# A change to a kernel

A Trainium2 kernel in Tile for eight cores. Each change is traced through the code before it is run; then its result is given, and at the end why.

## The inputs

From the reference program:

~~~python
D_MODEL = 2048
BATCH = 1
SEQ = 256
DEPTH = 2
HEAD_DIM = 128
N_MIX_HEADS = D_MODEL // HEAD_DIM
A_HEADS = 3 * N_MIX_HEADS // 4
A_WIDTH = A_HEADS * HEAD_DIM
B_GROUPS = N_MIX_HEADS - A_HEADS
B_GROUP_DIM = HEAD_DIM
B_WIDTH = B_GROUPS * B_GROUP_DIM
EVEN_IN_WIDTH = 3 * A_WIDTH + B_WIDTH
DILATED_CONFIGS = ((128, 1), (512, 4), (2048, 16))
C_HEADS = D_MODEL // (2 * HEAD_DIM)
C_QK_WIDTH = C_HEADS * 2 * HEAD_DIM
C_V_DIM = 2 * HEAD_DIM
ODD_IN_WIDTH = 2 * C_QK_WIDTH + C_HEADS * C_V_DIM
D_FF = 4 * D_MODEL
NUM_BUCKETS = 32
MAX_DISTANCE = 1024
BIAS_HEADS = A_HEADS + C_HEADS
Q_BLOCK = 128
NORM_EPS = 1e-6
NEG_INF = -1e30
N_EVEN = (DEPTH + 1) // 2
N_ODD = DEPTH // 2
kernel_name = "hybrid_dilated_fourier_diffattn_encoder"
_drawn_inputs = setup_float32
def setup_float32(seed: int = 0) -> dict:
    key = jax.random.key(0)
    ks = jax.random.split(key, 20)
    f32 = jnp.float32
    nrm = lambda k, shape, s: jax.random.normal(k, shape, f32) * s
    return {
        'x': nrm(ks[0], (BATCH, SEQ, D_MODEL), 1.0),
        'norm_mix_g': 1.0 + nrm(ks[1], (DEPTH, D_MODEL), 0.02),
        'norm_ffn_g': 1.0 + nrm(ks[2], (DEPTH, D_MODEL), 0.02),
        'norm_final_g': 1.0 + nrm(ks[3], (D_MODEL,), 0.02),
        'rel_bias_table': nrm(ks[4], (NUM_BUCKETS, BIAS_HEADS), 0.3),
        'w_in_even': nrm(ks[5], (N_EVEN, D_MODEL, EVEN_IN_WIDTH), D_MODEL ** -0.5),
        'w_fnet': nrm(ks[6], (N_EVEN, B_GROUPS, B_GROUP_DIM, B_GROUP_DIM), B_GROUP_DIM ** -0.5),
        'w_out_even': nrm(ks[7], (N_EVEN, D_MODEL, D_MODEL), D_MODEL ** -0.5),
        'w_qkv_odd': nrm(ks[8], (N_ODD, D_MODEL, ODD_IN_WIDTH), D_MODEL ** -0.5),
        'lambda_q1': nrm(ks[9], (N_ODD, HEAD_DIM), 0.1),
        'lambda_k1': nrm(ks[10], (N_ODD, HEAD_DIM), 0.1),
        'lambda_q2': nrm(ks[11], (N_ODD, HEAD_DIM), 0.1),
        'lambda_k2': nrm(ks[12], (N_ODD, HEAD_DIM), 0.1),
        'subln_g': 1.0 + nrm(ks[13], (N_ODD, C_V_DIM), 0.02),
        'w_out_odd': nrm(ks[14], (N_ODD, D_MODEL, D_MODEL), D_MODEL ** -0.5),
        'w_ff1': nrm(ks[15], (DEPTH, D_MODEL, D_FF), D_MODEL ** -0.5),
        'w_ff2': nrm(ks[16], (DEPTH, D_FF, D_MODEL), 0.5 * D_FF ** -0.5),
    }
def setup_float32(seed=0):
    import zlib
    import numpy as np
    out = dict(_drawn_inputs(seed))
    spreads = {}
    factors = {'norm_mix_g': 3.287,
     'norm_ffn_g': 3.589,
     'norm_final_g': 8.68,
     'lambda_q1': 3.092,
     'subln_g': 35.814,
     'lambda_q2': 3.531}
    for name, (base, spread) in spreads.items():
        noise = np.random.default_rng([zlib.crc32(name.encode()), seed]).standard_normal(out[name].shape)
        drawn = base * np.exp(spread * noise) if base else spread * noise
        out[name] = __import__('jax').numpy.asarray(drawn.astype(out[name].dtype))
    for name, factor in factors.items():
        out[name] = (out[name] * factor).astype(out[name].dtype)
    return out
def setup_inputs():
    return {k: jnp.asarray(v).astype(jnp.bfloat16) for k, v in setup_float32(0).items()}
~~~

## The kernel

This version passes the check below. Parts that the changes do not touch are left out, as marked.

~~~python
import math
import ml_dtypes
import numpy as np
import concourse.bass as bass
from concourse import mybir
BF = mybir.dt.bfloat16
F32 = mybir.dt.float32
HF = mybir.dt.float16
AF = mybir.ActivationFunctionType
OP = mybir.AluOpType
AX = mybir.AxisListType.X
D = 2048
EPS = 1e-6
GS = 16.0
FS = 4.0
# ... lines 16 to 19 left out
QSCALE = 1.0 / math.sqrt(128.0)
# ... lines 21 to 27 left out
def _bucket(rel):
    half, exact = 16, 8
    n = np.abs(rel)
    nf = np.maximum(n, 1).astype(np.float32)
    large = exact + (np.log(nf / np.float32(exact)) / np.float32(math.log(1024 / exact)) * np.float32(half - exact)).astype(np.int32)
    large = np.minimum(large, half - 1)
    return np.where(rel > 0, half, 0) + np.where(n < exact, n, large)
def _consts():
# ... lines 36 to 52 left out
    ident = np.eye(128)
    flip = np.eye(128)[::-1]
    big = np.concatenate([ident, cc, sc, cs, sn], axis=1).astype(np.float16)
    idfl = np.concatenate([ident, flip], axis=1).astype(bf)
    hsel = np.zeros((2, 128, 2), np.float32)
    hsel[0, :, 1] = 1.0
    hsel[1, :, 0] = 1.0
    return big, idfl, onehot.astype(bf), np.stack([lnc] * 12 + [0 * lnc] * 8).astype(np.float32), hsel
def kernel(tc, ins, outs):
# ... lines 62 to 67 left out
    hsel_d = nc.inline_tensor(hsel_np, name="hselc")
    x = ins["x"][0]
    w_in = ins["w_in_even"][0]
    w_qkv = ins["w_qkv_odd"][0]
    SYNC = mybir.DependencyInfo(mybir.DependencyClass.Sync, mybir.DependencyReason.DATA)
    from contextlib import ExitStack
    with ExitStack() as es:
# ... lines 75 to 89 stand in the diff
        nc.vector.memset(zer[:], 0.0)
        def mma(out, lhsT, rhs, start, stop):
            nc.tensor.matmul(out, lhsT, rhs, start=start, stop=stop, skip_group_check=True)
        bulk = []
        def bulk_dma(out, in_, depth=4):
            d = nc.sync.dma_start(out=out, in_=in_)
            if len(bulk) >= depth:
                tc.add_manual_dep(d.ins, bulk[-depth].ins.name, SYNC, reason="bulk depth")
            bulk.append(d)
            return d
        xs = A.tile([128, 2, 2048], BF, name="xs", tag="xs")
# ... lines 101 to 106 left out
        idfl = A.tile([128, 256], BF, name="idfl")
        nc.scalar.dma_start(out=idfl[:], in_=idfl_d[:])
        identb = idfl[:, 0:128]
        flip = idfl[:, 128:256]
        rows0 = A.tile([16, 128], BF, name="rows0")
# ... lines 112 to 114 left out
        tab = A.tile([32, 20], BF, name="tab")
        nc.gpsimd.dma_start(out=tab[:], in_=ins["rel_bias_table"][:])
        oneh = A.tile([32, 512], BF, name="oneh")
# ... lines 118 to 120 left out
        wq = [W.tile([128, 8, 256], BF, name=f"wq{i}", tag=f"wq{i}") for i in range(2)]
        wk = W.tile([128, 16, 256], BF, name="wk", tag="wk")
        wv = W.tile([128, 16, 256], BF, name="wv", tag="wv")
# ... lines 124 to 126 left out
        for j in range(4):
            ks = slice(j * 4, j * 4 + 4)
            bulk_dma(wq[j // 2][:, (j % 2) * 4:(j % 2) * 4 + 4, :], w_in_v[:, ks, bass.ds(colq, 256)], 5)
            bulk_dma(wk[:, ks, :], w_in_v[:, ks, bass.ds(col0 + 1536, 256)], 5)
            if j < 2:
                load_x(j + 2)
        for j in range(4):
            ks = slice(j * 4, j * 4 + 4)
            bulk_dma(wv[:, ks, :], w_in_v[:, ks, bass.ds(col0 + 3072, 256)], 4)
        gpid = nc.gpsimd.partition_id()
        gpf = nc.gpsimd.snap((gpid >> 2) & (gpid >> 1))
        big = A.tile([128, 1408], HF, name="big")
        bulk_dma(big[:], big_d[:])
        xo = A.tile([128, 2, 256], BF, name="xo")
        bulk_dma(xo[:], xv[:, :, bass.ds(pid * 256, 256)])
        ident = big[:, 0:128]
        ccos = big[:, 128:256]
        csin = big[:, 256:384]
        onesb = A.tile([128, 1], BF, name="onesb")
        nc.vector.memset(onesb[:], 1.0)
        identf = A.tile([128, 128], F32, name="identf")
        onesf = A.tile([128, 128], F32, name="onesf")
        nc.vector.memset(onesf[:], 1.0)
        warm = bank()
# ... lines 151 to 153 left out
        nc.gpsimd.tensor_copy(identf[:], identb)
        rp0 = bank(BF)
        nc.tensor.transpose(rp0[:, 0:16], rows0[:], idfl[0:16, 0:16])
        nc.vector.tensor_scalar(gm0[:], rp0[:, 0:16], 1.0 / GS, None, op0=OP.mult)
        ssq0 = A.tile([128, 2], F32, name="ssq0")
        ssqp = A.tile([128, 2, 4], F32, name="ssqp")
        xT = A.tile([128, 16, 256], HF, name="xT")
        junk = A.tile([128, 512], BF, name="junk", tag="ojk")
        junk2 = A.tile([128, 512], BF, name="junk2")
        def transpose_x(kq):
            tps = [bank(BF), bank(BF)]
            for k in range(4):
                for t in range(2):
                    kk = kq * 4 + k
                    c0 = (k // 2) * 256 + t * 128
                    nc.tensor.transpose(tps[k % 2][:, c0:c0 + 128], xs[:, t, kk * 128:(kk + 1) * 128], identb)
            for k in range(4):
                kk = kq * 4 + k
                tp = tps[k % 2][:, (k // 2) * 256:(k // 2 + 1) * 256]
                if k % 2 == 0:
                    nc.vector.tensor_scalar(xT[:, kk, :], tp, gm0[:, kk:kk + 1], None, op0=OP.mult)
                else:
                    nc.scalar.activation(xT[:, kk, :], tp, AF.Copy, scale=gm0[:, kk:kk + 1])
        def ssq_x(kq):
# ... lines 178 to 184 stand in the diff
                for c, nm in enumerate("qk"):
                    for k in range(kq * 4, kq * 4 + 4):
                        w = wq[k // 8][:, k % 8, sl * 128:(sl + 1) * 128] if nm == "q" else wk[:, k, sl * 128:(sl + 1) * 128]
                        mma((b1, b2)[sl][:, c * 256:(c + 1) * 256], w, xT[:, k, :], k == 0 and c == 0, k == 15)
        def proj_v(kq):
            for t in range(2):
                for k in range(kq * 4, kq * 4 + 4):
                    nc.tensor.matmul(bv[t][:, 0:256], xT[:, k, t * 128:(t + 1) * 128], wv[:, k, :], start=(k == 0), stop=(k == 15))
        toep = A.tile([128, 3, 384], BF, name="toep")
        epsg = A.tile([128, 1], F32, name="epsg")
        nc.vector.memset(epsg[:], EPS / (GS * GS))
        eps1 = A.tile([128, 1], F32, name="eps1")
        nc.vector.memset(eps1[:], EPS)
        def bias_tables():
            fps = bank()
            nc.tensor.matmul(fps[0:20, :], tab[:], oneh[:], start=True, stop=True)
            fsb = A.tile([20, 512], BF, name="fsb")
            nc.vector.tensor_tensor(fsb[:], fps[0:20, :], lnc[:], op=OP.add)
            fd = DP.tile([20, 512], BF, name="fd")
# ... lines 204 to 206 left out
            nc.gpsimd.dma_start(out=toep[:, 0:2], in_=src)
            fa = fd[bass.ds(gpid + 12, 1), 0:1]
            src = bass.AP(tensor=fa.tensor, offset=fa.offset, ap=[[1, 128], [1, 384]])
            nc.gpsimd.dma_start(out=toep[:, 2], in_=src)
        transpose_x(0)
        ssq_x(0)
# ... lines 213 to 244 stand in the diff
        rows = A.tile([14, 128], BF, name="rows")
        nc.gpsimd.dma_start(out=rows[0:2, :], in_=ins["norm_ffn_g"][0, bass.ds(gpid * 256, 256)].rearrange("(k p) -> k p", p=128))
        nc.gpsimd.dma_start(out=rows[2:4, :], in_=ins["norm_mix_g"][1, bass.ds(gpid * 256, 256)].rearrange("(k p) -> k p", p=128))
        nc.gpsimd.dma_start(out=rows[4:6, :], in_=ins["norm_ffn_g"][1, bass.ds(gpid * 256, 256)].rearrange("(k p) -> k p", p=128))
        nc.gpsimd.dma_start(out=rows[6:8, :], in_=ins["norm_final_g"][bass.ds(gpid * 256, 256)].rearrange("(k p) -> k p", p=128))
        nc.gpsimd.dma_start(out=rows[8:10, :], in_=ins["subln_g"][0].rearrange("(k p) -> k p", p=128))
        for i, nm in enumerate(("lambda_q1", "lambda_q2", "lambda_k1", "lambda_k2")):
            nc.gpsimd.dma_start(out=rows[10 + i:11 + i, :], in_=ins[nm][:])
        hsel = A.tile([128, 2], F32, name="hsel")
        nc.gpsimd.dma_start(out=hsel[:], in_=hsel_d[bass.ds(nc.s_assert_within(gpf, 0, 1), 1), :, :].rearrange("a p c -> p (a c)"))
        gfr = A.tile([128, 256], BF, name="gfr")
        nc.gpsimd.dma_start(out=gfr[:], in_=ins["norm_final_g"][bass.ds(gpid * 256, 256)].partition_broadcast(128))
        proj_qk(3)
        fw = bank()
# ... lines 259 to 261 left out
        wcs = A.tile([128, 512], HF, name="wcs")
        nc.scalar.activation(wcs[:], fw[:], AF.Copy, scale=math.sqrt(128.0) / math.sqrt(256.0 * 128.0))
        xres = A.tile([128, 2, 256], F32, name="xres")
        gc = A.tile([128, 14], F32, name="gc")
        nlam = A.tile([128, 1], F32, name="nlam")
        gsub = A.tile([128, 2], F32, name="gsub")
        def small_consts():
            rp = bank(BF)
            nc.tensor.transpose(rp[:, 0:14], rows[:], idfl[0:14, 0:14])
            nc.vector.tensor_copy(gc[:], rp[:, 0:14])
            nc.vector.tensor_scalar(gc[:, 0:8], gc[:, 0:8], 1.0 / GS, None, op0=OP.mult)
            lp = A.tile([128, 2], F32, name="lp")
            nc.vector.tensor_tensor(lp[:], gc[:, 10:12], gc[:, 12:14], op=OP.mult)
            lps = bank()
            nc.tensor.matmul(lps[:, 0:2], onesf[:], lp[:], start=True, stop=True)
            le = A.tile([128, 2], F32, name="le")
            nc.scalar.activation(le[:], lps[:, 0:2], AF.Exp)
            nc.vector.tensor_tensor(nlam[:], le[:, 1:2], le[:, 0:1], op=OP.subtract)
            nc.vector.tensor_scalar(nlam[:], nlam[:], -LAM_INIT, None, op0=OP.add)
            nc.vector.tensor_scalar(gsub[:], gc[:, 8:10], 1.0 - LAM_INIT, None, op0=OP.mult)
            rb = bank(BF)
            for cb in range(2):
                for t in range(2):
                    nc.tensor.transpose(rb[:, cb * 256 + t * 128:cb * 256 + (t + 1) * 128], xo[:, t, cb * 128:(cb + 1) * 128], identb)
            nc.vector.tensor_copy(xres[:].rearrange("p a b -> p (a b)"), rb[:, 0:512])
        def gather(out, in_, stream):
            with tc.collective(replica_groups=GROUPS, shared_outs=[out], sems=1, stream=stream) as cc:
                inc = cc.remote_dma_broadcast_einops(out, in_, remote_sem=cc.sems[0], repeat="R p f -> S p R f")
                cc.wait_inc(cc.sems[0], inc, acquire=[out])
        def alltoall(out, in_, stream):
            with tc.collective(replica_groups=GROUPS, shared_outs=[out], sems=1, stream=stream) as cc:
                inc = cc.remote_dma_broadcast_einops(out, in_, remote_sem=cc.sems[0], rearrange="R P S F -> S P R F")
                cc.wait_inc(cc.sems[0], inc, acquire=[out])
        def load_wout(name):
            w = W.tile([128, 16, 256], BF, name="wout", tag="wout")
# ... lines 297 to 300 left out
        def load_ff1(l):
            ts = {}
            v = ins["w_ff1"][l].rearrange("(r cb p) c -> cb p r c", cb=2, p=128)
            for cb in range(2):
                for j in range(8):
                    t = W.tile([128, 1024], BF, name=f"f1_{cb}_{j}", tag=f"f1_{cb}_{j}")
# ... lines 307 to 309 left out
        def load_ff2(l):
            ts = []
            v = ins["w_ff2"][l].rearrange("(k p) c -> p k c", p=128)
            for j in range(8):
                t = W.tile([128, 2048], BF, name=f"f2_{j}", tag=f"f2_{j}")
                for hf in range(2):
                    bulk_dma(t[:, hf * 1024:(hf + 1) * 1024], v[:, j, hf * 1024:(hf + 1) * 1024])
                ts.append(t)
            return ts
# ... lines 319 to 620 stand in the diff
            b = bank()
            for r in range(8):
                nc.tensor.matmul(b[:, 0:256], ident, rc[:, r, :], start=(r == 0), stop=(r == 7))
            xf = A.tile([128, 256], F32, name=f"xf{t}", tag=f"xf{t}")
            nc.vector.tensor_tensor(xf[:], b[:, 0:256], xtok[:, t, :], op=OP.add)
            st = A.tile([128, 129], F32, name=f"st{t}")
            fj = A.tile([128, 256], BF, name=f"fj{t}", tag="ojk")
            nc.scalar.activation(fj[:], xf[:], AF.Square, accum_out=st[:, 128:129])
            nc.vector.scalar_tensor_tensor(st[:, 0:128].bitcast(HF), xf[:], 1.0 / GS, gfr[:], op0=OP.mult, op1=OP.mult)
            gf = A.tile([128, 8, 129], F32, name=f"gf{t}", tag=f"gx{t}")
            gather(gf[:], st[:], "ab"[t])
            ss = A.tile([128, 1], F32, name=f"ssf{t}")
            nc.vector.tensor_reduce(ss[:], gf[:, :, 128:129].rearrange("p r o -> p (r o)"), axis=AX, op=OP.add)
            lg = A.tile([128, 1], F32, name=f"lgf{t}")
            nc.scalar.activation(lg[:], ss[:], AF.Ln, scale=1.0 / (D * GS * GS), bias=epsg[:])
            rf = A.tile([128, 1], F32, name=f"rf{t}")
            nc.scalar.activation(rf[:], lg[:], AF.Exp, scale=-0.5)
            for hf in range(2):
# ... lines 639 to 642 stand in the diff
~~~

## The check

Each version is built for the chip and then run in the instruction-level simulator with its race detector on. The run must end, and the outputs must be finite and agree with the reference within bounds. A version can fail by a data race, a semaphore race, a deadlock, NaN or inf, wrong values, a read of memory that it has not written, or a refusal by the build. The simulator fills memory that was never written with NaN and refuses most reads of bytes that still belong to an earlier tile. Tile gives a tile its slot at its first write; tiles of one tag take their slots in the order in which the code first writes them, while other ready work may be reordered; a deadlock over slots is found when the kernel is built.

## Change 1, to the kernel above

~~~diff
--- before.py
+++ after.py
@@ -75,15 +75,16 @@
         es.enter_context(nc.allow_non_contiguous_dma(reason="small loads"))
         W = es.enter_context(tc.sbuf_pool(name="W", bufs=1))
         A = es.enter_context(tc.sbuf_pool(name="A", bufs=1))
-        PP = es.enter_context(tc.psum_pool(name="P", bufs=4))
-        PA = es.enter_context(tc.psum_pool(name="PA", bufs=1))
+        PP = es.enter_context(tc.psum_pool(name="P", bufs=1))
         es.enter_context(tc.manual_schedule(engines={mybir.EngineType.PE}))
         DP = es.enter_context(tc.tile_pool(name="DR", bufs=1, space=bass.MemoryType.DRAM))
+        rot = [0]
+        def bk(i, dt=F32):
+            n = 512 if dt == F32 else 1024
+            return PP.tile([128, n], dt, name="bank", tag=f"b{i}")
         def bank(dt=F32):
-            n = 512 if dt == F32 else 1024
-            return PP.tile([128, n], dt, name="bank", tag="bank")
-        def accs():
-            return [PA.tile([128, 512], F32, name="acc", tag=f"acc{i}") for i in range(4)]
+            rot[0] = (rot[0] + 1) % 4
+            return bk(4 + rot[0], dt)
         head = ExitStack()
         head.enter_context(tc.manual_schedule(engines={mybir.EngineType.DVE, mybir.EngineType.Activation, mybir.EngineType.Pool}))
         zer = A.tile([128, 128], HF, name="zer")
@@ -178,7 +179,7 @@
             cs_ = slice(kq * 512, (kq + 1) * 512)
             nc.scalar.activation(junk[:], xs[:, 0, cs_], AF.Square, accum_out=ssqp[:, 0, kq:kq + 1])
             nc.vector.scalar_tensor_tensor(junk2[:], xs[:, 1, cs_], 1.0, xs[:, 1, cs_], op0=OP.mult, op1=OP.mult, accum_out=ssqp[:, 1, kq:kq + 1])
-        b1, b2, bv0, bv1_ = accs()
+        b1, b2, bv0, bv1_ = [bk(i) for i in range(4)]
         bv = (bv0, bv1_)
         def proj_qk(kq):
             for sl in range(2):
@@ -213,32 +214,31 @@
         transpose_x(1)
         bias_tables()
         ssq_x(1)
+        proj_qk(0)
         transpose_x(2)
         ssq_x(2)
+        proj_qk(1)
         transpose_x(3)
         ssq_x(3)
         nc.vector.tensor_reduce(ssq0[:].rearrange("p (t o) -> p t o", o=1), ssqp[:], axis=AX, op=OP.add)
-        proj_qk(0)
-        proj_qk(1)
-        def rstd_of(ssum, nm):
-            lg = A.tile([128, 2], F32, name="lg" + nm)
+        proj_qk(2)
+        def rstd_of(ssum, nm, n=2):
+            lg = A.tile([128, n], F32, name="lg" + nm)
             nc.scalar.activation(lg[:], ssum, AF.Ln, scale=1.0 / (D * GS * GS), bias=epsg[:])
-            r = A.tile([128, 2], F32, name="r" + nm)
+            r = A.tile([128, n], F32, name="r" + nm)
             nc.scalar.activation(r[:], lg[:], AF.Exp, scale=-0.5)
             return r
-        def rep_of(r, nm):
-            dg = A.tile([128, 2, 128], F32, name="dg" + nm, tag="dg")
-            for t in range(2):
+        def rep_of(r, nm, n=2):
+            dg = A.tile([128, n, 128], F32, name="dg" + nm, tag=f"dg{n}")
+            for t in range(n):
                 nc.vector.tensor_scalar(dg[:, t, :], identb, r[:, t:t + 1], None, op0=OP.mult)
             b = bank()
-            for t in range(2):
-                nc.tensor.matmul(b[:, t * 128:(t + 1) * 128], onesf[:], dg[:, t, :], start=True, stop=True)
-            R = A.tile([128, 256], F32, name="R" + nm, tag="Rrep")
-            nc.vector.tensor_copy(R[:], b[:, 0:256])
+            nc.tensor.matmul(b[:, 0:n * 128], onesf[:], dg[:].rearrange("p t c -> p (t c)"), start=True, stop=True)
+            R = A.tile([128, n * 128], F32, name="R" + nm, tag=f"R{n}" if n == 2 else "R" + nm[-1])
+            nc.vector.tensor_copy(R[:], b[:, 0:n * 128])
             return R
         r0 = rstd_of(ssq0[:], "0")
         R0 = rep_of(r0, "0")
-        proj_qk(2)
         head.close()
         wf = A.tile([128, 2, 128], BF, name="wf")
         nc.gpsimd.dma_start(out=wf[:], in_=ins["w_fnet"][0, bass.ds((gpid & 1) * 2, 2)].rearrange("g p c -> p g c"))
@@ -319,302 +319,293 @@
         wout0 = load_wout("w_out_even")
         ff1_0 = load_ff1(0)
         ff2_0 = load_ff2(0)
-        def logits(hd, qT, kT):
-            S = [bank(), bank()]
-            for t in range(2):
-                nc.tensor.matmul(S[t][:, 0:256], flip, toep[:, hd, 128 - t * 128:384 - t * 128], start=True, stop=False)
-                nc.tensor.matmul(S[t][:, 0:256], qT[:, t * 128:(t + 1) * 128], kT, start=False, stop=True)
-            return S
+        def logits(b, hd, t, q, k):
+            nc.tensor.matmul(b[:, 0:256], flip, toep[:, hd, 128 - t * 128:384 - t * 128], start=True, stop=False)
+            nc.tensor.matmul(b[:, 0:256], q, k, start=False, stop=True)
+            return b
         def softmax(S, nm, mul=None):
-            nm_ = A.tile([128, 2], F32, name="nm" + nm)
-            p = A.tile([128, 2, 256], HF, name="p" + nm)
-            s = A.tile([128, 2], F32, name="s" + nm)
-            rs = A.tile([128, 2], F32, name="rs" + nm)
-            dg = A.tile([128, 2, 128], HF, name="dgs" + nm)
-            for t in range(2):
-                nc.vector.tensor_reduce(nm_[:, t:t + 1], S[t][:, 0:256], axis=AX, op=OP.max, negate=True)
-            for t in range(2):
-                nc.scalar.activation(p[:, t, :], S[t][:, 0:256], AF.Exp, bias=nm_[:, t:t + 1], accum_out=s[:, t:t + 1])
-            for t in range(2):
-                nc.vector.reciprocal(rs[:, t:t + 1], s[:, t:t + 1])
-                if mul is None:
-                    nc.vector.tensor_scalar(dg[:, t, :], identb, rs[:, t:t + 1], None, op0=OP.mult)
-                else:
-                    nc.vector.tensor_scalar(dg[:, t, :], identb, rs[:, t:t + 1], mul, op0=OP.mult, op1=OP.mult)
+            mx = A.tile([128, 1], F32, name="mx" + nm)
+            p = A.tile([128, 256], HF, name="p" + nm)
+            sm = A.tile([128, 1], F32, name="sm" + nm)
+            rs = A.tile([128, 1], F32, name="rs" + nm)
+            dg = A.tile([128, 128], HF, name="sd" + nm)
+            nc.vector.tensor_reduce(mx[:], S[:, 0:256], axis=AX, op=OP.max, negate=True)
+            nc.scalar.activation(p[:], S[:, 0:256], AF.Exp, bias=mx[:], accum_out=sm[:])
+            nc.vector.reciprocal(rs[:], sm[:])
+            if mul is None:
+                nc.vector.tensor_scalar(dg[:], identb, rs[:], None, op0=OP.mult)
+            else:
+                nc.vector.tensor_scalar(dg[:], identb, rs[:], mul, op0=OP.mult, op1=OP.mult)
             return p, dg
-        def transpose_part(bs, p, dg, first=True, last=True):
+        def transpose_into(b, parts):
             for jb in range(2):
-                for t in range(2):
-                    mma(bs[jb][:, t * 128:(t + 1) * 128], p[:, t, jb * 128:(jb + 1) * 128], dg[:, t, :], first and t == 0, last)
-        def evac_pT(bs, nm):
-            pT = A.tile([128, 2, 256], HF, name="pT" + nm)
-            nc.vector.tensor_copy(pT[:, 0, :], bs[0][:, 0:256])
-            nc.scalar.copy(pT[:, 1, :], bs[1][:, 0:256])
-            return pT
-        def transposed(part, nm):
-            bs = [bank(), bank()]
-            transpose_part(bs, *part)
-            return evac_pT(bs, nm)
-        def qk_evac(b, R, nm):
-            q = A.tile([128, 256], HF, name="q" + nm)
-            k = A.tile([128, 256], HF, name="k" + nm)
-            nc.vector.scalar_tensor_tensor(q[:], b[:, 0:256], QSCALE, R[:], op0=OP.mult, op1=OP.mult)
-            nc.vector.tensor_tensor(k[:], b[:, 256:512], R[:], op=OP.mult)
-            return q, k
-        def v_evac(b, r, nm):
-            v = A.tile([128, 2, 256], HF, name="v" + nm)
-            nc.scalar.activation(v[:, 0, :], b[0][:, 0:256], AF.Copy, scale=r[:, 0:1])
-            nc.vector.tensor_scalar(v[:, 1, :], b[1][:, 0:256], r[:, 1:2], None, op0=OP.mult)
-            return v
-        q1, k1 = qk_evac(b1, R0, "a")
-        q2, k2 = qk_evac(b2, R0, "b")
+                for i, (p, dg) in enumerate(parts):
+                    nc.tensor.matmul(b[:, jb * 128:(jb + 1) * 128], p[:, jb * 128:(jb + 1) * 128], dg[:], start=(i == 0), stop=(i == len(parts) - 1))
+        def two(ap):
+            return ap.rearrange("p (a c) -> p a c", a=2)
+        def tok(t):
+            return slice(t * 128, (t + 1) * 128)
+        qs, ks_ = [], []
+        for sl, b in enumerate((b1, b2)):
+            q = A.tile([128, 256], HF, name=f"q0{sl}")
+            k = A.tile([128, 256], HF, name=f"k0{sl}")
+            nc.vector.scalar_tensor_tensor(q[:], b[:, 0:256], QSCALE, R0[:], op0=OP.mult, op1=OP.mult)
+            nc.vector.tensor_tensor(k[:], b[:, 256:512], R0[:], op=OP.mult)
+            qs.append(q)
+            ks_.append(k)
         proj_v(0)
-        S1 = logits(0, q1, k1[:])
-        p1, d1 = softmax(S1, "a")
-        S2 = logits(1, q2, k2[:])
-        p2, d2 = softmax(S2, "b")
+        sms = []
+        for sl in range(2):
+            Ss = [logits(bank(), sl, t, qs[sl][:, tok(t)], ks_[sl][:]) for t in range(2)]
+            sms.append([softmax(Ss[t], f"0{sl}{t}") for t in range(2)])
         proj_v(1)
         proj_v(2)
         fas = []
-        for i, q in enumerate((q1, q2)):
+        for i, q in enumerate(qs):
             fb = bank()
             for t in range(2):
-                nc.tensor.matmul(fb[:, t * 256:(t + 1) * 256], q[:, t * 128:(t + 1) * 128], wcs[:, i * 256:(i + 1) * 256], start=True, stop=True)
+                nc.tensor.matmul(fb[:, t * 256:(t + 1) * 256], q[:, tok(t)], wcs[:, i * 256:(i + 1) * 256], start=True, stop=True)
             fs = A.tile([128, 2, 256], HF, name=f"fas{i}")
             if i == 0:
                 nc.vector.tensor_copy(fs[:].rearrange("p a b -> p (a b)"), fb[:])
             else:
                 nc.scalar.copy(fs[:].rearrange("p a b -> p (a b)"), fb[:])
             fas.append(fs)
-        pT1 = transposed((p1, d1), "a")
-        pT2 = transposed((p2, d2), "b")
-        so = [A.tile([128, 256], HF, name=f"so{i}", tag=f"so{i}") for i in range(2)]
-        go = [A.tile([128, 8, 256], HF, name=f"go{i}", tag=f"go{i}") for i in range(2)]
+        pTs = []
+        for sl in range(2):
+            pT = A.tile([128, 2, 2, 128], HF, name=f"pT0{sl}")
+            for t in range(2):
+                b = bank()
+                transpose_into(b, [sms[sl][t]])
+                if t == 0:
+                    nc.vector.tensor_copy(pT[:, t].rearrange("p a b -> p (a b)"), b[:, 0:256])
+                else:
+                    nc.scalar.copy(pT[:, t].rearrange("p a b -> p (a b)"), b[:, 0:256])
+            pTs.append(pT)
         ob = bank()
         for sl in range(2):
             for i, (t, tr) in enumerate(((0, 0), (0, 1), (1, 0), (1, 1))):
                 off = 384 + tr * 512 + t * 256
                 nc.tensor.matmul(ob[:, sl * 256:(sl + 1) * 256], fas[sl][:, t, tr * 128:(tr + 1) * 128], big[:, off:off + 256], start=(i == 0), stop=(i == 3))
-        obs = A.tile([128, 512], F32, name="obs")
-        nc.vector.tensor_scalar(obs[:], ob[:], hsel[:, 0:1], None, op0=OP.mult)
+        obs = A.tile([128, 2, 2, 128], F32, name="obs")
+        nc.vector.tensor_scalar(obs[:].rearrange("p s t c -> p (s t c)"), ob[:], hsel[:, 0:1], None, op0=OP.mult)
         proj_v(3)
-        v0 = v_evac(bv, r0, "0")
-        for sl, pT in enumerate((pT1, pT2)):
+        v0 = A.tile([128, 2, 256], HF, name="v0")
+        nc.scalar.activation(v0[:, 0, :], bv[0][:, 0:256], AF.Copy, scale=r0[:, 0:1])
+        nc.vector.tensor_scalar(v0[:, 1, :], bv[1][:, 0:256], r0[:, 1:2], None, op0=OP.mult)
+        go = [A.tile([128, 8, 256], HF, name=f"go{i}", tag=f"go{i}") for i in range(2)]
+        for t in range(2):
             o = bank()
-            for jb in range(2):
-                nc.tensor.matmul(o[:, 0:256], v0[:, jb, sl * 128:(sl + 1) * 128], pT[:, jb, :], start=(jb == 0), stop=(jb == 1))
-            nc.vector.scalar_tensor_tensor(so[sl][:], o[:, 0:256], hsel[:, 1:2], obs[:, sl * 256:(sl + 1) * 256], op0=OP.mult, op1=OP.add)
-            gather(go[sl][:], so[sl][:], "ab"[sl])
+            for sl in range(2):
+                for jb in range(2):
+                    nc.tensor.matmul(o[:, tok(sl)], v0[:, jb, tok(sl)], pTs[sl][:, t, jb, :], start=(jb == 0), stop=(jb == 1))
+            so = A.tile([128, 256], HF, name=f"so{t}", tag=f"so{t}")
+            nc.vector.scalar_tensor_tensor(two(so[:]), two(o[:, 0:256]), hsel[:, 1:2], obs[:, :, t, :], op0=OP.mult, op1=OP.add)
+            gather(go[t][:], so[:], "ab"[t])
         small_consts()
         wq1v = w_qkv.rearrange("(r cb p) c -> cb p r c", cb=2, p=128)
         wqkv1 = {}
         def load_qkv1():
-            wqkv1["q"] = W.tile([128, 16, 256], BF, name="w1q", tag="wk")
-            wqkv1["k"] = W.tile([128, 16, 256], BF, name="w1k", tag="wv")
-            wqkv1["v", 0] = W.tile([128, 8, 256], BF, name="w1v0", tag="wq0")
-            wqkv1["v", 1] = W.tile([128, 8, 256], BF, name="w1v1", tag="wq1")
-            for cb in range(2):
-                for s3, nm in enumerate(("q", "k", "v")):
+            wqkv1["k"] = W.tile([128, 16, 256], BF, name="w1k", tag="wk")
+            wqkv1["q", 0] = W.tile([128, 8, 256], BF, name="w1q0", tag="wq0")
+            wqkv1["q", 1] = W.tile([128, 8, 256], BF, name="w1q1", tag="wq1")
+            wqkv1["v"] = W.tile([128, 16, 256], BF, name="w1v", tag="wv")
+            for s3, nm in ((1, "k"), (0, "q"), (2, "v")):
+                for cb in range(2):
                     for jh in range(2):
-                        if nm == "v":
-                            dst = wqkv1["v", cb][:, jh * 4:(jh + 1) * 4, :]
+                        if nm == "q":
+                            dst = wqkv1["q", cb][:, jh * 4:(jh + 1) * 4, :]
                         else:
                             dst = wqkv1[nm][:, cb * 8 + jh * 4:cb * 8 + (jh + 1) * 4, :]
                         bulk_dma(dst, wq1v[cb, :, jh * 4:(jh + 1) * 4, bass.ds(pid * 256 + s3 * 2048, 256)])
+        def wqkv(nm, kt):
+            return wqkv1["q", kt // 8][:, kt % 8, :] if nm == "q" else wqkv1[nm][:, kt, :]
         gx = [A.tile([128, 8, 256], HF, name=f"gx{i}", tag=f"gx{i}") for i in range(2)]
-        def scaled_residual(gcol, nm):
-            xg = A.tile([128, 2, 256], F32, name=f"xg{nm}", tag="xg")
+        def xt(t, kt):
+            return gx[t][:, kt % 8, tok(kt // 8)]
+        xg = A.tile([128, 2, 256], F32, name="xg")
+        def scaled_residual(gcol, t):
             for cb in range(2):
-                nc.vector.tensor_scalar(xg[:, cb, :], xres[:, cb, :], gc[:, gcol + cb:gcol + cb + 1], None, op0=OP.mult)
-            return xg
-        def residual(cb, ps, gcol, nm, xg):
-            g = gc[:, gcol + cb:gcol + cb + 1]
-            sx = A.tile([128, 256], HF, name=f"sx{nm}{cb}", tag=f"sx{cb}")
-            nc.vector.scalar_tensor_tensor(sx[:], ps, g, xg[:, cb, :], op0=OP.mult, op1=OP.add)
-            nc.vector.tensor_tensor(xres[:, cb, :], ps, xres[:, cb, :], op=OP.add)
-            sq = A.tile([128, 256], BF, name=f"sq{nm}{cb}", tag=f"sq{cb}")
-            nc.scalar.activation(sq[:], xres[:, cb, :], AF.Square)
-            return sx, sq
-        def ssq_mm(sqb, cb, sq):
+                nc.vector.tensor_scalar(xg[:, cb, tok(t)], xres[:, cb, tok(t)], gc[:, gcol + cb:gcol + cb + 1], None, op0=OP.mult)
+        def residual(t, b, gcol, ngcol, nm):
+            sx = A.tile([128, 256], HF, name=f"sx{nm}{t}", tag=f"sx{t}")
+            for cb in range(2):
+                nc.vector.scalar_tensor_tensor(sx[:, tok(cb)], b[:, tok(cb)], gc[:, gcol + cb:gcol + cb + 1], xg[:, cb, tok(t)], op0=OP.mult, op1=OP.add)
+            gather(gx[t][:], sx[:], "ab"[t])
+            nc.vector.tensor_tensor(xres[:, :, tok(t)], two(b[:, 0:256]), xres[:, :, tok(t)], op=OP.add)
+            sq = A.tile([128, 2, 128], BF, name=f"sq{nm}{t}", tag=f"sq{t}")
+            nc.scalar.activation(sq[:], xres[:, :, tok(t)], AF.Square)
+            if ngcol is not None:
+                scaled_residual(ngcol, t)
+            return sq
+        def stats(t, sq, nm):
+            b = bank()
+            for cb in range(2):
+                nc.tensor.matmul(b[:, 0:1], sq[:, cb, :], onesb[:], start=(cb == 0), stop=(cb == 1))
+            s1 = A.tile([128, 1], F32, name=f"s1{nm}{t}")
+            nc.vector.tensor_copy(s1[:], b[:, 0:1])
+            g1 = A.tile([128, 8, 1], F32, name=f"g1{nm}{t}")
+            gather(g1[:], s1[:], "cd"[t])
+            ss = A.tile([128, 1], F32, name=f"ss{nm}{t}")
+            nc.vector.tensor_reduce(ss[:], g1[:].rearrange("p r o -> p (r o)"), axis=AX, op=OP.add)
+            return rstd_of(ss[:], f"{nm}{t}", 1)
+        def out_proj(wo, gos, gcol, ngcol, nm):
+            sqs = []
             for t in range(2):
-                nc.tensor.matmul(sqb[:, cb * 2 + t:cb * 2 + t + 1], sq[:, t * 128:(t + 1) * 128], onesb[:], start=True, stop=True)
-        def ssq_gather(sqb, nm):
-            s4 = A.tile([128, 4], F32, name="s4" + nm)
-            nc.vector.tensor_copy(s4[:], sqb[:, 0:4])
-            g4 = A.tile([128, 8, 4], F32, name="g4" + nm)
-            gather(g4[:], s4[:], "s")
-            ss = A.tile([128, 2], F32, name="ss" + nm)
-            nc.vector.tensor_reduce(ss[:].rearrange("p (t o) -> p t o", o=1), g4[:].rearrange("p r (c t) -> p t (r c)", t=2), axis=AX, op=OP.add)
-            return rstd_of(ss[:], nm)
-        def reduce_sum(rc):
-            b = bank()
+                b = bank()
+                for cb in range(2):
+                    for kt in range(16):
+                        nc.tensor.matmul(b[:, tok(cb)], wo[:, kt, tok(cb)], gos[t][:, kt // 2, tok(kt % 2)], start=(kt == 0), stop=(kt == 15))
+                sqs.append(residual(t, b, gcol, ngcol, nm))
+            return sqs
+        def ff1(l, w1, sqs, nm, extra):
+            ffT = A.tile([128, 2, 8, 128], HF, name=f"ffT{l}", tag="ffT")
+            rr = [stats(0, sqs[0], nm), None]
             for t in range(2):
-                for r in range(8):
-                    nc.tensor.matmul(b[:, t * 128:(t + 1) * 128], rc[:, r, t * 128:(t + 1) * 128], ident, start=(r == 0), stop=(r == 7))
-            return b
-        def proj_and_ff1(l, wo, tiles, gcol, w1, nm, between):
-            xg = scaled_residual(gcol, nm)
-            banks = [bank(), bank()]
-            sqs = []
-            n = len(tiles)
-            for cb in range(2):
-                for i, (kt, ap) in enumerate(tiles):
-                    nc.tensor.matmul(banks[cb][:, 0:256], wo[:, kt, cb * 128:(cb + 1) * 128], ap, start=(i == 0), stop=(i == n - 1))
-                sx, sq = residual(cb, banks[cb][:, 0:256], gcol, nm, xg)
-                gather(gx[cb][:], sx[:], "ab"[cb])
-                sqs.append(sq)
-            sqb = bank()
-            for cb in range(2):
-                ssq_mm(sqb, cb, sqs[cb])
-            r = ssq_gather(sqb, nm)
-            fb = accs()
-            for cb in range(2):
-                for m in range(8):
-                    for j in range(8):
-                        mma(fb[m // 2][:, (m % 2) * 256:(m % 2 + 1) * 256], w1[cb, j][:, m * 128:(m + 1) * 128], gx[cb][:, j, :], cb == 0 and j == 0 and m % 2 == 0, cb == 1 and j == 7)
-                    if cb == 0 and m == 7:
-                        between()
-                        R = rep_of(r, "f" + nm)
-            ffT = A.tile([128, 8, 256], HF, name=f"ffT{l}", tag="ffT")
-            for i in range(4):
-                rl = A.tile([128, 512], F32, name=f"rl{l}{i}", tag=f"rl{i % 2}")
-                for z in range(2):
-                    zs = slice(z * 256, (z + 1) * 256)
-                    nc.vector.scalar_tensor_tensor(rl[:, zs], fb[i][:, zs], 0.0, R[:], op0=OP.max, op1=OP.mult)
-                nc.scalar.activation(ffT[:, 2 * i:2 * i + 2, :].rearrange("p a b -> p (a b)"), rl[:], AF.Square, scale=1.0 / FS)
+                fb = [bk(2 * t), bk(2 * t + 1)]
+                for kt in range(16):
+                    for m in range(8):
+                        mma(fb[m // 4][:, tok(m % 4)], w1[kt // 8, kt % 8][:, tok(m)], xt(t, kt), kt == 0 and m % 4 == 0, kt == 15)
+                    if t == 0 and kt == 1:
+                        rr[1] = stats(1, sqs[1], nm)
+                    if t == 0 and kt == 9:
+                        extra()
+                    if kt == 11:
+                        R = rep_of(rr[t], f"{nm}{t}", 1)
+                for i in range(2):
+                    rl = A.tile([128, 4, 128], F32, name=f"rl{l}{t}{i}", tag=f"rl{i}")
+                    nc.vector.scalar_tensor_tensor(rl[:], fb[i][:].rearrange("p (m c) -> p m c", m=4), 0.0, R[:].unsqueeze(1).to_broadcast([128, 4, 128]), op0=OP.max, op1=OP.mult)
+                    nc.scalar.activation(ffT[:, t, 4 * i:4 * i + 4, :], rl[:], AF.Square, scale=1.0 / FS)
             return ffT
-        def ff2_chunk(ffT, w2, t, g, snd, view):
-            b = bank()
-            for ft in range(8):
-                nc.tensor.matmul(b[:], ffT[:, ft, t * 128:(t + 1) * 128], view(w2[ft][:], g), start=(ft == 0), stop=(ft == 7))
-            if g % 2 == 0:
-                nc.scalar.activation(snd, view(b[:], None), AF.Copy, scale=FS * FS)
-            else:
-                nc.vector.tensor_scalar(snd, view(b[:], None), FS * FS, None, op0=OP.mult)
-        def ff2_by_columns(ffT, w2, at_half):
+        def ff2(ffT, w2, part):
             recv = []
-            for cb in range(2):
-                def view(ap, g):
-                    if g is None:
-                        return ap.rearrange("p (r b) -> p r b", r=4)
-                    return ap.rearrange("p (r c b) -> p r c b", r=8, c=2)[:, g * 4:(g + 1) * 4, cb, :]
-                snd = A.tile([128, 8, 256], HF, name=f"snd{cb}", tag=f"snd{cb}")
-                for t in range(2):
-                    for g in range(2):
-                        ff2_chunk(ffT, w2, t, g, snd[:, g * 4:(g + 1) * 4, t * 128:(t + 1) * 128], view)
-                    if cb == 1 and t == 0:
-                        at_half(recv[0])
-                rc = A.tile([128, 8, 256], HF, name=f"rc{cb}", tag=f"rc{cb}")
-                alltoall(rc[:], snd[:], "ab"[cb])
+            for t in range(2):
+                snd = A.tile([128, 8, 256], HF, name=f"snd{t}", tag=f"snd{t}")
+                for g in range(4):
+                    b = bank()
+                    for ft in range(8):
+                        nc.tensor.matmul(b[:], ffT[:, t, ft, :], w2[ft][:, g * 512:(g + 1) * 512], start=(ft == 0), stop=(ft == 7))
+                    dst = snd[:, g * 2:(g + 1) * 2, :].rearrange("p r b -> p (r b)")
+                    if g % 2 == 0:
+                        nc.scalar.activation(dst, b[:], AF.Copy, scale=FS * FS)
+                    else:
+                        nc.vector.tensor_scalar(dst, b[:], FS * FS, None, op0=OP.mult)
+                    if t == 1 and g == 1:
+                        part(0, recv[0])
+                rc = A.tile([128, 8, 256], HF, name=f"rc{t}", tag=f"rc{t}")
+                alltoall(rc[:], snd[:], "ab"[t])
                 recv.append(rc)
             return recv[1]
-        def ff2_by_tokens(ffT, w2, part):
-            recv = []
-            for t in range(2):
-                def view(ap, g):
-                    if g is None:
-                        return ap
-                    return ap[:, g * 512:(g + 1) * 512]
-                snd = A.tile([128, 8, 256], HF, name=f"snt{t}", tag=f"snd{t}")
-                for g in range(4):
-                    ff2_chunk(ffT, w2, t, g, snd[:, g * 2:(g + 1) * 2, :].rearrange("p r b -> p (r b)"), view)
-                    if t == 1 and g == 1:
-                        part(0, recv[0])
-                rc = A.tile([128, 8, 256], HF, name=f"rct{t}", tag=f"rc{t}")
-                alltoall(rc[:], snd[:], "ab"[t])
-                recv.append(rc)
-            part(1, recv[1])
-        tl = [(2 * r + w_, go[w_][:, r, :]) for w_ in range(2) for r in range(8)]
-        keep = {}
-        def half0(rc):
-            keep["xg"] = scaled_residual(2, "b")
-            b = reduce_sum(rc)
-            sx, keep["sq"] = residual(0, b[:, 0:256], 2, "b", keep["xg"])
-            gather(gx[0][:], sx[:], "a")
-        ffT = proj_and_ff1(0, wout0, tl, 0, ff1_0, "a", lambda: None)
-        rc1 = ff2_by_columns(ffT, ff2_0, half0)
+        for t in range(2):
+            scaled_residual(0, t)
+        sqs = out_proj(wout0, go, 0, 2, "a")
+        ffT = ff1(0, ff1_0, sqs, "a", lambda: None)
+        sqb = {}
+        def reduce0(t, rc):
+            b = bank()
+            for cb in range(2):
+                for r in range(8):
+                    nc.tensor.matmul(b[:, tok(cb)], rc[:, r, tok(cb)], ident, start=(r == 0), stop=(r == 7))
+            sqb[t] = residual(t, b, 2, 4, "b")
+        rc1 = ff2(ffT, ff2_0, reduce0)
         load_qkv1()
         wout1 = load_wout("w_out_odd")
         ff1_1 = load_ff1(1)
         ff2_1 = load_ff2(1)
-        bq0, bq1, bva, bvb = accs()
-        bq = (bq0, bq1)
-        bv1 = (bva, bvb)
-        def qk_part(cb, c, which):
-            nm, off = (("q", 0), ("k", 256))[which]
-            for j in range(8):
-                mma(bq[c][:, off:off + 256], wqkv1[nm][:, cb * 8 + j, c * 128:(c + 1) * 128], gx[cb][:, j, :], cb == 0 and j == 0 and which == 0, cb == 1 and j == 7)
-        def v_part(cb, t):
-            for j in range(8):
-                nc.tensor.matmul(bv1[t][:, 0:256], gx[cb][:, j, t * 128:(t + 1) * 128], wqkv1["v", cb][:, j, :], start=(cb == 0 and j == 0), stop=(cb == 1 and j == 7))
-        sqb = bank()
-        ssq_mm(sqb, 0, keep["sq"])
-        qk_part(0, 0, 0)
-        qk_part(0, 0, 1)
-        qk_part(0, 1, 0)
-        b = reduce_sum(rc1)
-        sx, sq = residual(1, b[:, 0:256], 2, "b", keep["xg"])
-        gather(gx[1][:], sx[:], "b")
-        qk_part(0, 1, 1)
-        ssq_mm(sqb, 1, sq)
-        r2_ = ssq_gather(sqb, "b")
-        v_part(0, 0)
-        v_part(0, 1)
-        qk_part(1, 0, 0)
-        qk_part(1, 0, 1)
-        R1 = rep_of(r2_, "b")
-        q, k = qk_evac(bq[0], R1, "10")
-        qk_part(1, 1, 0)
-        S = logits(2, q, k[:])
-        pd0 = softmax(S, "10")
-        qk_part(1, 1, 1)
-        q, k = qk_evac(bq[1], R1, "11")
-        v_part(1, 0)
-        S = logits(2, q, k[:])
-        pd1 = softmax(S, "11", nlam[:])
-        v_part(1, 1)
-        v1 = v_evac(bv1, r2_, "1")
-        ab = [bank(), bank()]
-        transpose_part(ab, *pd0, last=False)
-        transpose_part(ab, *pd1, first=False)
-        aT = evac_pT(ab, "1")
-        ot = [bank(), bank()]
-        for t in range(2):
+        def qk_part(b, c0, nm, sl, t, first):
+            for kt in range(16):
+                mma(b[:, c0:c0 + 128], wqkv(nm, kt)[:, tok(sl)], xt(t, kt), first and kt == 0, kt == 15)
+        def v_part(b, t, half):
+            for kt in range(half * 8, half * 8 + 8):
+                nc.tensor.matmul(b[:, 0:256], xt(t, kt), wqkv("v", kt), start=(kt == 0), stop=(kt == 15))
+        q1 = A.tile([128, 2, 256], HF, name="q1")
+        k1 = A.tile([128, 2, 256], HF, name="k1")
+        v1 = A.tile([128, 2, 256], HF, name="v1")
+        def evac_qk(dst, b, c0, t, R, mul):
+            Rb = R[:].unsqueeze(1).to_broadcast([128, 2, 128])
+            nc.vector.scalar_tensor_tensor(dst[:, :, tok(t)], two(b[:, c0:c0 + 256]), mul, Rb, op0=OP.mult, op1=OP.mult)
+        qk0 = bk(0)
+        qk_part(qk0, 0, "k", 0, 0, True)
+        rr0 = stats(0, sqb[0], "b")
+        qk_part(qk0, 128, "k", 1, 0, False)
+        qk_part(qk0, 256, "q", 0, 0, False)
+        reduce0(1, rc1)
+        qk_part(qk0, 384, "q", 1, 0, False)
+        R = rep_of(rr0, "b0", 1)
+        evac_qk(k1, qk0, 0, 0, R, 1.0)
+        evac_qk(q1, qk0, 256, 0, R, QSCALE)
+        vb0 = bk(1)
+        v_part(vb0, 0, 0)
+        rr1 = stats(1, sqb[1], "b")
+        v_part(vb0, 0, 1)
+        nc.scalar.activation(v1[:, 0, :], vb0[:, 0:256], AF.Copy, scale=rr0[:])
+        kb1 = bk(2)
+        qk_part(kb1, 0, "k", 0, 1, True)
+        qk_part(kb1, 128, "k", 1, 1, False)
+        R = rep_of(rr1, "b1", 1)
+        evac_qk(k1, kb1, 0, 1, R, 1.0)
+        qb1 = bk(3)
+        qk_part(qb1, 0, "q", 0, 1, True)
+        qk_part(qb1, 128, "q", 1, 1, False)
+        evac_qk(q1, qb1, 0, 1, R, QSCALE)
+        sm1 = []
+        Ss = [logits(bank(), 2, 0, q1[:, c, tok(0)], k1[:, c, :]) for c in range(2)]
+        sm1.append([softmax(Ss[c], f"1{c}0", nlam[:] if c else None) for c in range(2)])
+        vb1 = bk(0)
+        v_part(vb1, 1, 0)
+        Ss = [logits(bank(), 2, 1, q1[:, c, tok(1)], k1[:, c, :]) for c in range(2)]
+        sm1.append([softmax(Ss[c], f"1{c}1", nlam[:] if c else None) for c in range(2)])
+        v_part(vb1, 1, 1)
+        nc.scalar.activation(v1[:, 1, :], vb1[:, 0:256], AF.Copy, scale=rr1[:])
+        aT = A.tile([128, 2, 256], HF, name="aT")
+        ot = [None, None]
+        def mix(t):
+            b = bk(1 + t)
+            transpose_into(b, sm1[t])
+            nc.vector.tensor_copy(aT[:, t, :], b[:, 0:256])
+        def values(t):
+            ot[t] = bk((3, 0)[t])
             for jb in range(2):
-                nc.tensor.matmul(ot[t][:, 0:256], aT[:, jb, t * 128:(t + 1) * 128], v1[:, jb, :], start=(jb == 0), stop=(jb == 1))
-        ojk = A.tile([128, 512], BF, name="ojk", tag="ojk")
-        osq = A.tile([128, 2], F32, name="osq")
-        on = A.tile([128, 2, 256], HF, name="on")
-        for t in range(2):
-            nc.scalar.activation(ojk[:, t * 256:(t + 1) * 256], ot[t][:, 0:256], AF.Square, accum_out=osq[:, t:t + 1])
-        for t in (1, 0):
-            nc.vector.tensor_copy(on[:, t, :], ot[t][:, 0:256])
-        olg = A.tile([128, 2], F32, name="olg")
-        nc.scalar.activation(olg[:], osq[:], AF.Ln, scale=1.0 / 256, bias=eps1[:])
-        ors = A.tile([128, 2], F32, name="ors")
-        nc.scalar.activation(ors[:], olg[:], AF.Exp, scale=-0.5)
-        od = A.tile([128, 2, 128], HF, name="od")
-        for t in range(2):
-            nc.vector.tensor_scalar(od[:, t, :], identb, ors[:, t:t + 1], None, op0=OP.mult)
-        so1 = [A.tile([128, 256], HF, name=f"so1{i}", tag=f"so{i}") for i in range(2)]
+                nc.tensor.matmul(ot[t][:, 0:256], aT[:, t, tok(jb)], v1[:, jb, :], start=(jb == 0), stop=(jb == 1))
         go1 = [A.tile([128, 8, 256], HF, name=f"go1{i}", tag=f"go{i}") for i in range(2)]
-        oT = [bank(), bank()]
-        for e in range(2):
-            for t in range(2):
-                nc.tensor.matmul(oT[e][:, t * 128:(t + 1) * 128], on[:, t, e * 128:(e + 1) * 128], od[:, t, :], start=True, stop=True)
-        nc.vector.tensor_scalar(so1[0][:], oT[0][:, 0:256], gsub[:, 0:1], None, op0=OP.mult)
-        nc.scalar.activation(so1[1][:], oT[1][:, 0:256], AF.Copy, scale=gsub[:, 1:2])
-        for e in range(2):
-            gather(go1[e][:], so1[e][:], "ab"[e])
-        tl = [(2 * r + e, go1[e][:, r, :]) for e in range(2) for r in range(8)]
+        def sub_norm(t):
+            oj = A.tile([128, 256], BF, name=f"oj{t}", tag="ojk")
+            osq = A.tile([128, 1], F32, name=f"osq{t}")
+            nc.scalar.activation(oj[:], ot[t][:, 0:256], AF.Square, accum_out=osq[:])
+            lg = A.tile([128, 1], F32, name=f"olg{t}")
+            nc.scalar.activation(lg[:], osq[:], AF.Ln, scale=1.0 / 256, bias=eps1[:])
+            ors = A.tile([128, 1], F32, name=f"ors{t}")
+            nc.scalar.activation(ors[:], lg[:], AF.Exp, scale=-0.5)
+            on = A.tile([128, 256], HF, name=f"on{t}")
+            nc.vector.tensor_copy(on[:], ot[t][:, 0:256])
+            od = A.tile([128, 128], HF, name=f"od{t}")
+            nc.vector.tensor_scalar(od[:], identb, ors[:], None, op0=OP.mult)
+            return on, od
+        def send_o(t, on, od):
+            b = bk(1 + t)
+            for e in range(2):
+                nc.tensor.matmul(b[:, tok(e)], on[:, tok(e)], od[:], start=True, stop=True)
+            so = A.tile([128, 256], HF, name=f"so1{t}", tag=f"so{t}")
+            for e in range(2):
+                nc.vector.tensor_scalar(so[:, tok(e)], b[:, tok(e)], gsub[:, e:e + 1], None, op0=OP.mult)
+            gather(go1[t][:], so[:], "ab"[t])
+        mix(0)
+        values(0)
+        mix(1)
+        n0 = sub_norm(0)
+        values(1)
+        n1 = sub_norm(1)
+        send_o(0, *n0)
+        send_o(1, *n1)
+        sqs = out_proj(wout1, go1, 4, None, "c")
         xtok = A.tile([128, 2, 256], F32, name="xtok")
         def token_major_residual():
             for t in range(2):
                 b = bank()
                 for cb in range(2):
-                    nc.tensor.matmul(b[:, cb * 128:(cb + 1) * 128], xres[:, cb, t * 128:(t + 1) * 128], identf[:], start=True, stop=True)
+                    nc.tensor.matmul(b[:, tok(cb)], xres[:, cb, tok(t)], identf[:], start=True, stop=True)
                 nc.scalar.copy(xtok[:, t, :], b[:, 0:256])
-        ffT = proj_and_ff1(1, wout1, tl, 4, ff1_1, "c", token_major_residual)
+        ffT = ff1(1, ff1_1, sqs, "c", token_major_residual)
         fin = A.tile([128, 2, 2048], BF, name="fin", tag="xs")
         out = outs[0][0]
         def final_part(t, rc):
@@ -639,4 +630,4 @@
                 cs_ = slice(hf * 1024, (hf + 1) * 1024)
                 nc.vector.tensor_scalar(fin[:, t, cs_].rearrange("p (r c) -> p r c", r=4), gf[:, hf * 4:(hf + 1) * 4, 0:128].bitcast(HF), rf[:], None, op0=OP.mult)
                 nc.sync.dma_start(out=out[t * 128:(t + 1) * 128, cs_], in_=fin[:, t, cs_])
-        ff2_by_tokens(ffT, ff2_1, final_part)
+        final_part(1, ff2(ffT, ff2_1, final_part))
~~~

### Trace

1. Hunks in order.
 - Pools: PP goes to `bufs=1` with tags `b0`..`b7`. `bank()` rotates over b4..b7 (first call b5), and `bk(i)` names a bank. PA and `accs` go.
 - Head: b1, b2, bv0, bv1_ become b0..b3, and `proj_qk(0..2)` interleaves with the transposes.
 - `rstd_of` and `rep_of` gain `n`, with tags `dg1/dg2` and `R2/R0/R1`. `rep_of` is one matmul.
 - Body: softmax, residual, stats, out projection, ff1 and layer-1 attention work per token half t. Stats gathers shrink to [128,1] on streams "c" and "d". `wk` now holds k, `wq0/1` hold q and `wv` holds v.
 - Tail: `final_part(1, ff2(...))`.

2. Can the rotation deadlock, since PE is in program order and each tag has one slot? Calls: warm b5, rp0 b6, tps b7/b4, tps b5/b6, fps b7, tps b4/b5, tps b6/b7, rep_of b4, fw b5. Layer-0 logits take b6,b7,b4,b5; fas b6,b7; pT b4..b7; ob b4; o b5,b6; small_consts b7,b4,b5; out_proj b6,b7; stats b4. In ff1: stats b5, rep_of b6, rep_of b7. Each but `warm`, which nothing reads, is filled and drained by DVE or ACT without a PE instruction later than its next user. In the middle, `reduce0(1, rc1)` inside qk0 takes one bank and evacuates it before four further calls. No cycle here.

3. Fixed banks. Layer-0 ff1 takes b0,b1 (t=0) and b2,b3 (t=1). Their earlier tiles, q/k and v accumulators, were read before `v0`. Layer 1: qk0 b0, vb0 b1, kb1 b2, qb1 b3, vb1 b0. vb1 needs both `evac_qk(..., qk0, ...)` calls, whose R comes from a `rep_of` earlier on PE. `mix(0)` takes b1 after v1 row 0 drains vb0. `values(0)` takes b3 after q1 is drained, `mix(1)` b2, `values(1)` b0 after vb1 is drained. `send_o(0)` b1 and `send_o(1)` b2 follow the aT copies. The order is acyclic.

4. Written-bits. In ff1, start is `kt == 0 and m % 4 == 0`, with m inside kt. m=0 clears fb[0], m=1..3 find clear bits and overwrite, and m=4 clears fb[1]. At kt=1 and kt=15 no start is set, so all add. qk0 starts only on "k", sl 0; the other three column groups find clear bits, because that start cleared the bank's bits and nothing else writes their columns meanwhile. The Trainium skill (PSUM) says a first matmul clears the bank's bits and not its data. So `out_proj`, where cb=1 starts after cb=0 finished, keeps cb=0. The same closes `transpose_into`, whose two parts finish per jb, and `o` per sl.

5. Layer-0 attention indices. `p` is [query, 256 keys]; `p[:, jb block].T @ dg` gives [key, query], stored `pT[:, t, jb]`. The value product uses `v0[:, jb, tok(sl)]` against it: [dim, query]. `so[:, tok(sl)]` adds `obs[:, :, t, :]`; ob columns are sl*256 + t*128 + c, so that matches [s, t, c]. In `out_proj`, kt=2r+sl reads `gos[t][:, kt // 2, tok(kt % 2)]`, which is rank r, head sl. kt=15 gives rank 7, head 1.

6. Residual. `xg` is first filled by `scaled_residual(0, t)`, after `small_consts` wrote xres and gc. `sx` reads xg, xres is then updated, and xg is refilled with columns 2, then 4. The last call passes None. The gains are ffn0, mix1 and ffn1, as `rows` loads them. `sx[:, tok(cb)]` gathered to gx[t] is read by `xt`: rank kt%8, half kt//8. Weight layouts `(r cb p)` give tile index cb*8+r. These agree for ff1, q, k and v; `wqkv("q", 15)` is tile 1, row 7.

7. Stats. `sq[:, cb, :]` times onesb sums channels to [128 tokens,1], cb 0 and 1 accumulate, and eight ranks are gathered and reduced. `rstd_of` carries the GS factor as before. `rep_of` with n=1 gives R[p,c]=r[c], broadcast over m or sl through `unsqueeze(1).to_broadcast`. One operand of that instruction is PSUM and the other SBUF, which the Trainium skill (PSUM) permits, since only a second PSUM input fails.

8. Layer-1 attention. `k1[:, sl, tok(t)]` is complete for both t before the first logits. The two softmaxes for one t accumulate, the second scaled by nlam. `aT[:, t, tok(jb)]` has keys of block jb on partitions, and `v1[:, jb, :]` matches. `send_o` forms [dim, token], scales by gsub e, and kt=2r+e in `out_proj` matches the 256-wide value of head r.

9. ff2. snd[t] has [token, rank, 256]; rc[:, r, :] is rank r's partial. `reduce0` uses rc as the stationary operand against ident, giving [channel, token], the layout of xres. For t=1, g=1 calls `part(0, recv[0])` after the first alltoall was appended. `final_part(1, ...)` receives recv[1].

10. Shared buffers across cores. gx is one tile written by three gathers per half, named in `shared_outs`. Each later gather comes after the last `xt` read of the previous contents. gf reuses the tag afterwards. Every core has the same program, so order on streams a to d agrees and no cross-core cycle forms. Each g1 tile is used once, and a 4-byte send has no stated refusal.

11. Does SBUF still hold? W: 98304 bytes per partition. A's larger tiles come to about 110976, taking lnc, whose lines are left out, as 2048. Small tiles padded to 32 bytes are about 2688. Total 211968 against 212992 for the roughly 208 KiB the Trainium skill (SBUF) gives. Growth is about 2208: dg1 512, R0 and R1 1024, the rest small. It fits by about 1 KiB, the narrowest place found; left-out lines could change that margin.

12. Moved head work: `proj_qk(0)` reads xT for k=0..3, written by `transpose_x(0)`, and weights loaded without any PE result. `proj_qk(1)` follows `transpose_x(1)`, and `proj_qk(2)` follows `transpose_x(3)`. Oj0 and oj1 share `ojk` with junk, whose use has ended. ACT and DVE both read ot[t]; Tile serializes readers of one bank.

13. Weighing: no certain fault was traced. The residual risks are the SBUF margin and the collectives' unseen builder rules. The riskiest new access is vb1's reuse of b0, closed by `evac_qk(q1, qk0, 256, 0, R, QSCALE)` preceding it without needing later PE work. The forecast is a pass.

Verdict before the run: it passes the check (chance of passing: 77 in 100).

### Result

The version passed the check.

## Why change 1 passed

A near version read memory that it had not written, or went out of bounds:

~~~text
concourse.bass_interp.WorkerFailure: Worker process crashed during simulation: 1 (exit code 1), 2 (exit code 1), 3 (exit code 1), 4 (exit code 1), 5 (exit code 1), 6 (exit code 1), 7 (exit code 1), 8 (exit code 1)
Worker 1 raised RuntimeError: Attempt to read data for sbuf tensor xg_660 (id: 108) accessed memory that's uninitialized
(The other workers' errors are in this exception's `raised`, and on stderr.)
~~~

From that version to this one:

~~~diff
--- before.py
+++ after.py
@@ -497,4 +497,6 @@
                 recv.append(rc)
             return recv[1]
+        for t in range(2):
+            scaled_residual(0, t)
         sqs = out_proj(wout0, go, 0, 2, "a")
         ffT = ff1(0, ff1_0, sqs, "a", lambda: None)
~~~

The easiest place to break was the first read of `xg`. `residual` reads `xg[:, cb, tok(t)]` before it refills the tile through `if ngcol is not None: scaled_residual(ngcol, t)`. The first trip, `out_proj(wout0, go, 0, 2, "a")`, therefore needs a fill from outside. The code supplies it with `for t in range(2): scaled_residual(0, t)`, placed after `small_consts()` has written `gc` and `xres`.

The near version differs only by those two lines. Its message names the tile, `xg_660`, as uninitialized memory that was read. The message does not print the reading instruction; the only one in the printed code that reads `xg` is the `scalar_tensor_tensor` that writes `sx`. Later trips are covered by the refill: column 2 after the first residual, column 4 after the second, none after the last.

The deciding rule comes from the code and the message: a tile refilled at the end of each use needs a write before its first use. The change made `xg` one tile carried across calls, where the old `scaled_residual` made and filled its own on every call.

Space also held: 98304 + 110976 + 2688 = 211968 bytes against about 208 KiB, with left-out lines assumed.

On a chip. No chip run of this version is shown, and a pass in the simulator leaves that open.

The trace in hindsight. Step 6 decided it: it places the first `xg` fill before the first read and follows the refills. Step 13 names vb1's bank as the riskiest access instead; that access is also closed.

Step 3 is false in "were read before `v0`": the v accumulators in b2 and b3 are read by the two instructions that write `v0`; only q/k came earlier. The bank order stands.

Step 10 is false in "gx is one tile": the code makes two, `gx0` and `gx1`, each written by three gathers.

Step 11's sums recount, and its margin of about 1 KiB rested on left-out lines; the build settles that it fits. Step 10's freedom from cross-core cycles leaned on unseen collective code; the pass shows none in the simulator only.

To carry over. When a change turns a per-call scratch tile into one tile refilled at the end of each use, check that something writes it before the first use, after the inputs of that write exist.
